# A change to a kernel

A Trainium2 kernel in Tile for eight cores. Each change is traced through the code before it is run; then its result is given, and at the end why.

## The inputs

From the reference program:

~~~python
D_MODEL = 1024
BATCH = 1
SEQ = 512
DEPTH = 2
GRID_W = 64
CTX_LEN = 256
FOUR_GROUPS = 4
FOUR_GROUP_W = D_MODEL // 16
FOUR_WIDTH = FOUR_GROUPS * FOUR_GROUP_W
RET_HEADS = 4
RET_HEAD_DIM = (3 * D_MODEL // 8) // 4
RET_WIDTH = RET_HEADS * RET_HEAD_DIM
NA_HEADS = 6
NA_HEAD_DIM = (3 * D_MODEL // 8) // 6
NA_WIDTH = NA_HEADS * NA_HEAD_DIM
PROJ_WIDTH = FOUR_WIDTH + 4 * RET_WIDTH + 3 * NA_WIDTH
SPLIT_IDX = (FOUR_WIDTH,
             FOUR_WIDTH + RET_WIDTH,
             FOUR_WIDTH + 2 * RET_WIDTH,
             FOUR_WIDTH + 3 * RET_WIDTH,
             FOUR_WIDTH + 4 * RET_WIDTH,
             FOUR_WIDTH + 4 * RET_WIDTH + NA_WIDTH,
             FOUR_WIDTH + 4 * RET_WIDTH + 2 * NA_WIDTH)
RET_CHUNK = 128
NA_WIN_ROWS = 8
NA_WIN_COLS = 16
NA_QBLOCK_COLS = 16
NA_KBLOCK_COLS = NA_QBLOCK_COLS + NA_WIN_COLS
D_FF = ((8 * D_MODEL // 3 + 255) // 256) * 256
ROPE_BASE = 10000.0
NORM_EPS = 1e-6
NEG_INF = -1e30
_drawn_inputs = setup_float32
def setup_float32(seed: int = 0) -> dict:
    key = jax.random.key(0)
    ks = jax.random.split(key, 20)
    nrm = lambda k, shape, s: jax.random.normal(k, shape, jnp.float32) * s
    gamma0 = 1.0 - 2.0 ** (-5.0 - np.arange(RET_HEADS))
    logit0 = jnp.asarray(np.log(gamma0 / (1.0 - gamma0)).astype(np.float32))
    return {
        "x": nrm(ks[0], (BATCH, SEQ, D_MODEL), 1.0),
        "c": nrm(ks[1], (BATCH, D_MODEL), 1.0),
        "ctx": nrm(ks[2], (BATCH, CTX_LEN, D_MODEL), 1.0),
        "c_ctx": nrm(ks[3], (D_MODEL,), 1.0),
        "w_ada": nrm(ks[4], (DEPTH, D_MODEL, 6 * D_MODEL), 0.5 * D_MODEL ** -0.5),
        "b_ada": nrm(ks[5], (DEPTH, 6 * D_MODEL), 0.01),
        "g_mix": 1.0 + nrm(ks[6], (DEPTH, D_MODEL), 0.05),
        "w_in": nrm(ks[7], (DEPTH, D_MODEL, PROJ_WIDTH), D_MODEL ** -0.5),
        "ret_decay_logit": logit0[None, None, :] + nrm(ks[8], (DEPTH, 2, RET_HEADS), 0.1),
        "ret_norm_g": 1.0 + nrm(ks[9], (DEPTH, RET_WIDTH), 0.05),
        "w_four": nrm(ks[10], (DEPTH, FOUR_WIDTH, FOUR_WIDTH), FOUR_WIDTH ** -0.5),
        "na_rpb": nrm(ks[11], (DEPTH, NA_HEADS, 2 * NA_WIN_ROWS - 1, 2 * NA_WIN_COLS - 1), 0.1),
        "w_out": nrm(ks[12], (DEPTH, D_MODEL, D_MODEL), D_MODEL ** -0.5),
        "g_ffn": 1.0 + nrm(ks[13], (DEPTH, D_MODEL), 0.05),
        "w1": nrm(ks[14], (DEPTH, D_MODEL, D_FF), D_MODEL ** -0.5),
        "w3": nrm(ks[15], (DEPTH, D_MODEL, D_FF), D_MODEL ** -0.5),
        "w2": nrm(ks[16], (DEPTH, D_FF, D_MODEL), D_FF ** -0.5),
        "g_final": 1.0 + nrm(ks[17], (D_MODEL,), 0.05),
    }
def setup_float32(seed=0):
    import zlib
    import numpy as np
    out = dict(_drawn_inputs(seed))
    spreads = {}
    factors = {'b_ada': 3.607, 'g_mix': 2.967, 'ret_norm_g': 6.584, 'na_rpb': 8.0, 'g_ffn': 6.245}
    for name, (base, spread) in spreads.items():
        noise = np.random.default_rng([zlib.crc32(name.encode()), seed]).standard_normal(out[name].shape)
        drawn = base * np.exp(spread * noise) if base else spread * noise
        out[name] = jnp.asarray(drawn.astype(out[name].dtype))
    for name, factor in factors.items():
        out[name] = (out[name] * factor).astype(out[name].dtype)
    return out
def setup_inputs():
    return {k: jnp.asarray(v).astype(jnp.bfloat16) for k, v in setup_float32(0).items()}
~~~

## The kernel

This version passes the check below.

~~~python
import numpy as np
import ml_dtypes
import concourse.bass as bass
from concourse import mybir
from concourse.expressions import s_assert_within, smax, smin
BF = mybir.dt.bfloat16
F32 = mybir.dt.float32
I32 = mybir.dt.int32
ACT = mybir.ActivationFunctionType
ALU = mybir.AluOpType
AX = mybir.AxisListType
G8 = [list(range(8))]
D = 1024
NEG = -1e30
EPS = 1e-6
KS = 96 ** -0.5
def input_shard_spec():
    c8 = ("core_a", "core_b", "hbm")
    return {
        "x": (None, None, c8),
        "ctx": (None, None, c8),
        "w_out": (None, None, c8),
        "w1": (None, None, c8),
        "w3": (None, None, c8),
        "w2": (None, c8, None),
        "g_mix": (None, c8),
        "g_ffn": (None, c8),
        "g_final": (c8,),
    }
def _tables():
    bf = ml_dtypes.bfloat16
    p = np.arange(128)
    ident = np.eye(128)
    tok = np.arange(512)
    nat = (tok % 8) * 64 + tok // 8
    row, col = nat // 64, nat % 64
    inv = 10000.0 ** (-np.arange(24) / 24.0)
    ar, ac = inv[:, None] * row[None], inv[:, None] * col[None]
    cos = np.zeros((128, 512)); sin = np.zeros((128, 512))
    cos[:96] = np.concatenate([np.cos(ar), np.cos(ar), np.cos(ac), np.cos(ac)])
    sin[:96] = np.concatenate([np.sin(ar), np.sin(ar), np.sin(ac), np.sin(ac)])
    perm = np.zeros((128, 128))
    for b in (0, 48):
        for i in range(24):
            perm[b + 24 + i, b + i] = -1.0
            perm[b + i, b + 24 + i] = 1.0
    w = np.arange(64)
    aw = 2 * np.pi * np.outer(w, w) / 64
    cw = np.zeros((128, 128))
    cw[:64, :64] = np.cos(aw); cw[:64, 64:] = -np.sin(aw)
    masks = []
    for j, c0 in ((0, 0), (1, 8), (3, 32)):
        cq = 16 * j + p // 8
        ws = np.clip(cq - 8, 0, 48)
        kc = c0 + np.arange(256) // 8
        masks.append((kc[None] >= ws[:, None]) & (kc[None] < ws[:, None] + 16))
    cb = np.concatenate([ident, perm, cw, cos, sin] + [np.where(m, 3e38, NEG) for m in masks], 1).astype(bf)
    nj = np.stack([nat[kb * 128 + p] for kb in range(4)], 1)
    lj = np.stack([p, p + 128], 1)
    m2 = np.stack([p < 64, p >= 64], 1)
    cf = np.concatenate([ident, nj, lj, m2], 1).astype(np.float32)
    def dft(n, pos):
        a = 2 * np.pi * ((pos[:, None] * pos[None]) % n) / n
        t = np.stack([np.cos(a), np.sin(a)], 1) / np.sqrt(n * 64.0)
        return np.ascontiguousarray(t.reshape(n // 128, 128, 2, n).transpose(1, 0, 2, 3)).astype(bf)
    return cb, cf, dft(512, nat), dft(256, np.arange(256))
def kernel(tc, ins, outs):
    nc = tc.nc
    pid = nc.partition_id()
    from contextlib import ExitStack
    es = ExitStack()
    with es:
        const = es.enter_context(tc.sbuf_pool(name="const", bufs=1))
        wp = es.enter_context(tc.sbuf_pool(name="wp", bufs=1))
        wk = es.enter_context(tc.sbuf_pool(name="wk", bufs=2))
        big = es.enter_context(tc.sbuf_pool(name="big", bufs=1))
        rxp = es.enter_context(tc.sbuf_pool(name="rxp", bufs=3))
        ps = es.enter_context(tc.psum_pool(name="ps", bufs=1))
        _body(tc, nc, ins, outs, pid, const, wp, wk, big, rxp, ps)
def _body(tc, nc, ins, outs, pid, const, wp, wk, big, rxp, ps):
    V, S, P, T = nc.vector, nc.scalar, nc.gpsimd, nc.tensor
    b4 = pid % 4
    isb = pid // 4
    bb = smax(pid, 4) - 4
    hs = bb + bb // 2
    qoff = smin(pid, 4) * 96 + isb * 1152 + hs * 64 + 256
    goff = smin(pid, 4) * 96 + bb * 64 + 1408 - isb * 1792
    qoff = s_assert_within(qoff, 256, 2048)[0]
    goff = s_assert_within(goff, 0, 1696)[0]
    hs = s_assert_within(hs, 0, 4)[0]
    cbn, cfn, dln, dcn = _tables()
    cb = const.tile([128, cbn.shape[1]], BF, name="cb")
    cf = const.tile([128, cfn.shape[1]], F32, name="cf")
    tdl = const.tile([128, 4, 2, 512], BF, name="tdl")
    tdc = const.tile([128, 2, 2, 256], BF, name="tdc")
    ident, perm, cw = cb[:, 0:128], cb[:, 128:256], cb[:, 256:384]
    cosT, sinT = cb[:, 384:896], cb[:, 896:1408]
    msk = lambda v: cb[:, 1408 + 256 * v:1664 + 256 * v]
    identf = cf[:, 0:128]
    nj = lambda kb: cf[:, 128 + kb:129 + kb]
    lj = lambda lb: cf[:, 132 + lb:133 + lb]
    hm = lambda h: cf[:, 134 + h:135 + h]
    onesb = const.tile([128, 128], BF, name="onesb")
    onesf = const.tile([128, 128], F32, name="onesf")
    V.memset(onesb[:], 1.0)
    V.memset(onesf[:], 1.0)
    prow = const.tile([14, 128], BF, name="prow")
    prow2 = const.tile([5, 128], BF, name="prow2")
    P.memset(prow2[:], 0.0)
    ld = nc.sync.dma_start
    la = nc.scalar.dma_start
    cbd = nc.inline_tensor(cbn, name="tab_cb")
    nc_cf = nc.inline_tensor(cfn, name="tab_cf")
    cv = const.tile([128, 2, 8], BF, name="cv")
    la(out=cv[:, 0, :], in_=ins["c"][0].rearrange("(p k) -> p k", k=8))
    la(out=cv[:, 1, :], in_=ins["c_ctx"][:].rearrange("(p k) -> p k", k=8))
    la(out=prow[0:12, :], in_=ins["b_ada"][:, :].rearrange("l (j n) -> (l j) n", j=6)[:, bass.ds(pid * 128, 128)])
    la(out=prow[12:14, :], in_=ins["g_mix"][:, :])
    wada = [wp.tile([128, 8, 6, 128], BF, name=f"wada{l}", tag="wada") for l in range(2)]
    def load_ada(l, j0, j1):
        src = ins["w_ada"][l].rearrange("(p k) (j n) -> p k j n", k=8, j=6)
        return [ld(out=wada[l][:, :, j, :], in_=src[:, :, j, bass.ds(pid * 128, 128)]) for j in range(j0, j1)]
    load_ada(0, 0, 2)
    csil = const.tile([128, 8, 2], BF, name="csil")
    S.activation(csil[:], cv[:].rearrange("p v k -> p k v"), ACT.Silu)
    xin = const.tile([128, 6, 128], BF, name="xin")
    la(out=cb[:, 0:128], in_=cbd[:, 0:128])
    la(out=xin[:, 0:2, :], in_=ins["ctx"][0].rearrange("(t p) f -> p t f", p=128))
    la(out=xin[:, 2:6, :], in_=ins["x"][0].rearrange("(t p) f -> p t f", p=128))
    la(out=cf[:, 128:], in_=nc_cf[:, 128:])
    ld(out=prow2[0:2, :], in_=ins["g_ffn"][:, :])
    ld(out=prow2[2:3, :], in_=ins["g_final"][:].unsqueeze(0))
    ld(out=prow2[3:5, 0:96], in_=ins["ret_norm_g"][:, bass.ds(b4 * 96, 96)])
    dk = const.tile([128, 4], BF, name="dk")
    ld(out=dk[:].rearrange("p (l d) -> p l d", l=2),
       in_=ins["ret_decay_logit"][:, :, bass.ds(b4, 1)].rearrange("l d o -> o l d").broadcast_to([128, 2, 2]))
    ld(out=cf[:, 0:128], in_=nc_cf[:, 0:128])
    win = [wp.tile([128, 8, 4, 128], BF, name=f"win{l}", tag="win") for l in range(2)]
    wo = [wp.tile([128, 8, 128], BF, name=f"wo{l}") for l in range(2)]
    woh = [wp.tile([128, 2, 128], BF, name=f"woh{l}") for l in range(2)]
    wtop = [wp.tile([128, 2, 128], BF, name=f"wtop{l}") for l in range(2)]
    wf = [wp.tile([128, 2, 256], BF, name=f"wf{l}") for l in range(2)]
    w1 = [wp.tile([128, 8, 352], BF, name=f"w1{l}", tag="w1") for l in range(2)]
    w3 = [wp.tile([128, 8, 352], BF, name=f"w3{l}", tag="w3") for l in range(2)]
    w2 = [wp.tile([128, 3, 1024], BF, name=f"w2{l}", tag="w2") for l in range(2)]
    for l in range(2):
        P.memset(wo[l][64:128, 0:4, :], 0.0)
        P.memset(woh[l][:], 0.0)
    FULL, HALF = [0, 2, 3, 5], [1, 4]
    def load_win(l):
        v = ins["w_in"][l].rearrange("(k p) c -> p k c", p=128)
        r = [ld(out=win[l][:, :, j, :], in_=v[:, :, bass.ds(qoff + 384 * j, 128)]) for j in range(3)]
        return r + [ld(out=win[l][:, :, 3, :], in_=v[:, :, bass.ds(goff, 128)])]
    def load_wo(l):
        w = ins["w_out"][l]
        r = [ld(out=wo[l][0:96, 0:4, :], in_=w[256:640, :].rearrange("(h p) c -> p h c", p=96))]
        for i in range(4):
            r.append(ld(out=wo[l][0:64, 4 + i, :], in_=w[640 + 64 * FULL[i]:704 + 64 * FULL[i], :]))
        for i in range(2):
            r.append(ld(out=woh[l][0:64, i, :], in_=w[640 + 64 * HALF[i]:704 + 64 * HALF[i], :]))
        r.append(ld(out=wtop[l][:], in_=w[0:256, :].rearrange("(t p) c -> p t c", p=128)))
        r.append(ld(out=wf[l][:], in_=ins["w_four"][l].rearrange("(t p) c -> p t c", p=128)))
        return r
    def load_ffn(l):
        r = [ld(out=w1[l][:], in_=ins["w1"][l].rearrange("(k p) c -> p k c", p=128))]
        r.append(ld(out=w3[l][:], in_=ins["w3"][l].rearrange("(k p) c -> p k c", p=128)))
        r.append(ld(out=w2[l][:, 0:2, :], in_=ins["w2"][l][0:256, :].rearrange("(t p) c -> p t c", p=128)))
        r.append(ld(out=w2[l][0:96, 2, :], in_=ins["w2"][l][256:352, :]))
        return r
    erow = const.tile([128, 2, 2, 288], BF, name="erow")
    zer = const.tile([128, 1152], BF, name="zer")
    P.memset(zer[:], 0.0)
    rown = nc.dram_tensor("rpbown", [2, 2, 15, 32], BF)
    rscr = nc.dram_tensor("rpbscr", [128, 1152], BF)
    lp = nc.gpsimd.dma_start
    lp(out=rown[:, :, :, 31:32], in_=zer[0:60, 0:1])
    for l in range(2):
        lp(out=rown[l, :, :, 0:31], in_=ins["na_rpb"][l][bass.ds(hs, 2), :, :])
    lp(out=rscr[:, :], in_=zer[:])
    for i in range(4):
        lp(out=bass.AP(rscr, i * 288 + 1, [[9217, 16], [1152, 8], [1, 256]]),
           in_=bass.AP(rown, i * 480 + 7 * 32, [[0, 16], [-32, 8], [1, 256]]))
    lp(out=erow[:].rearrange("p l h t -> p (l h t)"), in_=rscr[:, :])
    load_win(0)
    dep = mybir.DependencyInfo(mybir.DependencyClass.Sync, mybir.DependencyReason.DATA)
    def late_loads(gate):
        q = [ld(out=cb[:, 128:], in_=cbd[:, 128:])]
        q.append(ld(out=tdc[:], in_=nc.inline_tensor(dcn, name="tab_dc")[:, :, :, :]))
        q += load_wo(0)
        q += load_ada(0, 2, 4)
        q.append(ld(out=tdl[:], in_=nc.inline_tensor(dln, name="tab_dl")[:, :, :, :]))
        q += load_ada(0, 4, 6)
        q += load_ffn(0)
        for x in q:
            tc.add_manual_dep(x.ins, gate.ins.name, dep, reason="pace")
    def late_loads1(gate):
        q = load_ada(1, 0, 2) + load_ada(1, 4, 6) + load_win(1) + load_ada(1, 2, 4) + load_wo(1) + load_ffn(1)
        for i, x in enumerate(q):
            tc.add_manual_dep(x.ins, (gate if i < 2 else q[i - 2]).ins.name, dep, reason="pace")
    lnk = const.tile([128, 1], F32, name="lnk")
    P.memset(lnk[:], float(np.log(KS)))
    rowp = const.tile([128, 512], F32, name="rowp")
    delta = const.tile([128, 1280], F32, name="delta")
    P.iota(rowp[:], [[1, 64], [64, 8]], base=0, channel_multiplier=0, allow_small_or_imprecise_dtypes=True)
    P.iota(delta[:, 0:896], [[1, 112], [64, 8]], base=-48, channel_multiplier=0, allow_small_or_imprecise_dtypes=True)
    P.iota(delta[:, 896:1280], [[1, 384]], base=-128, channel_multiplier=-1, allow_small_or_imprecise_dtypes=True)
    P.tensor_scalar(delta[:, 0:896], delta[:, 0:896], nj(0), None, ALU.subtract)
    Bp = [big.tile([128, 2, 3, 384], BF, name=f"Bp{l}") for l in range(2)]
    for l in range(2):
        P.memset(Bp[l][:, :, :, 0:64], NEG)
        P.memset(Bp[l][:, :, :, 320:384], NEG)
    junk = const.tile([128, 1], F32, name="junk")
    def table(f):
        S.activation(junk[:], lnk[:], f)
    def mm(name="mm"):
        return ps.tile([128, 512], F32, name="pmm", tag="mm", bufs=4)
    def po():
        return ps.tile([128, 512], F32, name="pso", tag="o", bufs=2)
    def pt(dt=F32):
        n = 512 if dt == F32 else 1024
        return ps.tile([128, n], dt, name="pst", tag="t", bufs=2)
    def rsqrt(out, in_, n, scale):
        x, y, a, t, m = [wk.tile([128, 4], I32 if i == 1 else F32, name=f"rq{i}", bufs=3)[:, 0:n] for i in range(5)]
        V.tensor_scalar(x, in_, scale, EPS, ALU.mult, ALU.add)
        V.tensor_scalar(y, x.bitcast(I32), -0.5, 1597463007.0, ALU.mult, ALU.add)
        yf = y.bitcast(F32)
        V.tensor_tensor(a, yf, yf, ALU.mult)
        V.tensor_scalar(m, yf, 0.375, None, ALU.mult)
        V.tensor_tensor(t, a, x, ALU.mult)
        V.scalar_tensor_tensor(a, t, -10.0 / 3.0, t, ALU.add, ALU.mult)
        V.scalar_tensor_tensor(out, a, 5.0, m, ALU.add, ALU.mult)
    trig = []
    def exchange(*xs):
        with tc.collective(replica_groups=G8, shared_outs=[x[1] for x in xs], sems=len(xs)) as cc:
            inc = []
            for (kind, dst, src, _), r in zip(xs, cc.sems):
                kw = {"repeat": "R p f -> S p R f"} if kind == "g" else {"rearrange": "R p S f -> S p R f"}
                inc.append(cc.remote_dma_broadcast_einops(dst, src, remote_sem=r, **kw))
                trig.append(cc.last_trigger)
            for (kind, dst, src, _), r, i in zip(xs, cc.sems, inc):
                cc.wait_inc(r, i, acquire=[dst])
        return [x[3] for x in xs]
    pp = const.tile([128, 24], F32, name="pp")
    tp = pt(BF)
    T.transpose(tp[:, 0:14], prow[:], ident[0:14, 0:14])
    V.tensor_copy(pp[:, 0:14], tp[:, 0:14])
    ada = [const.tile([128, 6, 2], F32, name=f"ada{l}") for l in range(2)]
    gsm = [const.tile([128, 2], F32, name=f"gsm{l}") for l in range(2)]
    gsf = [const.tile([128, 2], F32, name=f"gsf{l}") for l in range(2)]
    def do_ada(l, j0, j1):
        p = pt()
        for j in range(j0, j1):
            for k in range(8):
                T.matmul(p[:, 2 * j:2 * j + 2], lhsT=wada[l][:, k, j, :], rhs=csil[:, k, :], start=k == 0, stop=k == 7)
        for j in range(j0, j1):
            V.tensor_scalar(ada[l][:, j, :], p[:, 2 * j:2 * j + 2], pp[:, 6 * l + j:6 * l + j + 1], None, ALU.add)
        for (j, gs, gi) in ((1, gsm[l], 12 + l), (4, gsf[l], 14 + l)):
            if j0 <= j < j1:
                V.tensor_scalar(gs[:], ada[l][:, j, :], 1.0, pp[:, gi:gi + 1], ALU.add, ALU.mult)
    do_ada(0, 0, 2)
    xr = const.tile([128, 768], F32, name="xr")
    tx = pt(BF)
    for t in range(6):
        T.transpose(tx[:, t * 128:(t + 1) * 128], xin[:, t, :], ident)
    V.tensor_copy(xr[:, 0:256], tx[:, 0:256])
    for t in range(4):
        cp = V.tensor_copy if t < 2 else S.copy
        cp(xr[:, 256:768].rearrange("p (c r) -> p r c", r=8)[:, 2 * t:2 * t + 2, :],
                      tx[:, 256 + t * 128:384 + t * 128].rearrange("p (r c) -> p r c", r=2))
    CH = [(0, 1), (256, 0), (512, 0)]
    def new_pay():
        return wk.tile([128, 131], F32, name="pay", bufs=3)
    last = []
    def prep_x(c, gs, sh, payf):
        c0, v = CH[c]
        x = xr[:, c0:c0 + 256]
        pay = payf[:].bitcast(BF)
        sq = wk.tile([128, 256], BF, name="sq")
        S.activation(sq[:], x, ACT.Square)
        V.tensor_scalar(pay[:, 0:256], x, gs[:, v:v + 1], None, ALU.mult)
        V.tensor_copy(pay[:, 256:258], sh)
        p = pt()
        for t in range(2):
            T.matmul(p[:, t:t + 1], lhsT=sq[:, t * 128:(t + 1) * 128], rhs=onesb[:, 0:1], start=True, stop=True)
        last.append(V.tensor_copy(payf[:, 129:131], p[:, 0:2]))
    def xX(payf):
        rx = rxp.tile([128, 8, 131], F32, name="rx", bufs=4)
        return "g", rx[:], payf[:], rx
    def xM(c):
        rm = rxp.tile([128, 8, 384], BF, name="rm", bufs=2)
        return "g", rm[:], mixp[c][:], rm
    def xA(snd):
        rr = rxp.tile([128, 8, 256], BF, name="rr", bufs=2)
        return "a", rr[:], snd[:], rr
    def send_x(c, gs, sh):
        payf = new_pay()
        prep_x(c, gs, sh, payf)
        return exchange(xX(payf))[0]
    def stats(rxf, need_rb=True):
        ss = wk.tile([128, 2], F32, name="ss")
        V.tensor_reduce(ss[:], rxf[:, :, 129:131].rearrange("p r t -> p t r"), AX.X, ALU.add)
        rs = wk.tile([128, 2], F32, name="rs", bufs=4)
        rsqrt(rs[:], ss[:], 2, 1.0 / D)
        rb = None
        if need_rb:
            dg = wk.tile([128, 256], F32, name="dg")
            for t in range(2):
                V.tensor_scalar(dg[:, t * 128:(t + 1) * 128], identf, rs[:, t:t + 1], None, ALU.mult)
            p = pt()
            T.matmul(p[:, 0:256], lhsT=onesf[:], rhs=dg[:], start=True, stop=True)
            rb = wk.tile([128, 256], F32, name="rb", bufs=3)
            S.copy(rb[:], p[:, 0:256])
        return rs, rb
    pays = [new_pay() for c in range(3)]
    for c in range(3):
        prep_x(c, gsm[0], ada[0][:, 0, :], pays[c])
    rx1 = exchange(*[xX(p) for p in pays])
    late_loads(trig[2])
    lgt = const.tile([128, 4], F32, name="lgt")
    nlg = const.tile([128, 4], F32, name="nlg")
    ksid = const.tile([128, 128], BF, name="ksid")
    tmp4 = const.tile([128, 4], F32, name="tmp4")
    EL = [big.tile([128, 1280 if l == 0 else 896], BF, name=f"EL{l}") for l in range(2)]
    Dx = [big.tile([128, 2, 512], BF, name=f"Dx{l}") for l in range(2)]
    def decay_setup():
        V.tensor_scalar(ksid[:], ident, KS, None, ALU.mult)
        V.tensor_scalar(tmp4[:], dk[:], -1.0, None, ALU.mult)
        V.tensor_tensor(tmp4[:], tmp4[:], dk[:], ALU.min)
        a = S.activation(tmp4[:], tmp4[:], ACT.Exp)
        tc.add_manual_dep(a.ins, last[2].ins.name, dep, reason="order")
        tp2 = pt(BF)
        T.transpose(tp2[:, 0:5], prow2[:], ident[0:5, 0:5])
        V.tensor_copy(pp[:, 14:19], tp2[:, 0:5])
        S.activation(tmp4[:], tmp4[:], ACT.Ln, bias=1.0)
        V.tensor_scalar(lgt[:], dk[:], 0.0, None, ALU.min)
        V.tensor_tensor(lgt[:], lgt[:], tmp4[:], ALU.subtract)
        V.tensor_scalar(nlg[:], lgt[:], -1.0, None, ALU.mult)
    def decay_ctx():
        a2 = wk.tile([128, 1280], F32, name="da2", bufs=1)
        V.tensor_scalar(a2[:, 896:1280], delta[:, 896:1280], nlg[:, 1:2], None, ALU.mult)
        V.scalar_tensor_tensor(a2[:, 896:1280], delta[:, 896:1280], lgt[:, 0:1], a2[:, 896:1280], ALU.mult, ALU.min)
        S.activation(EL[0][:, 896:1280], a2[:, 896:1280], ACT.Exp, bias=lnk[:])
        V.tensor_tensor(EL[0][:, 1024:1152], EL[0][:, 1024:1152], ksid[:], ALU.add)
    def decay(l):
        lf, lb_ = lgt[:, 2 * l:2 * l + 1], lgt[:, 2 * l + 1:2 * l + 2]
        nlf, nlb = nlg[:, 2 * l:2 * l + 1], nlg[:, 2 * l + 1:2 * l + 2]
        n = 896
        bi = wk.tile([128, 2, 2], F32, name="dbi")
        b5 = wk.tile([128, 1], F32, name="db5")
        l2 = cf[:, 132:134]
        V.tensor_scalar(bi[:, 0, :], l2, -1.0, 256.0, ALU.mult, ALU.add)
        V.tensor_scalar(bi[:, 0, :], bi[:, 0, :], lf, None, ALU.mult)
        V.tensor_scalar(bi[:, 1, :], l2, lb_, None, ALU.mult)
        V.tensor_scalar(b5[:], lb_, 512.0, None, ALU.mult)
        a2 = wk.tile([128, 1280], F32, name="da2", bufs=1)
        V.tensor_scalar(a2[:, 0:n], delta[:, 0:n], nlb, None, ALU.mult)
        V.scalar_tensor_tensor(a2[:, 0:n], delta[:, 0:n], lf, a2[:, 0:n], ALU.mult, ALU.min)
        S.activation(bi[:], bi[:], ACT.Exp, bias=lnk[:])
        e1 = wk.tile([128, 512], F32, name="de1", bufs=1)
        e2 = wk.tile([128, 512], F32, name="de2", bufs=1)
        S.activation(e1[:], rowp[:], ACT.Exp, scale=lf)
        S.activation(e2[:], rowp[:], ACT.Exp, bias=b5[:], scale=nlb)
        S.activation(EL[l][:, 0:896], a2[:, 0:896], ACT.Exp, bias=lnk[:])
        V.tensor_tensor(EL[l][:, 384:512], EL[l][:, 384:512], ksid[:], ALU.add)
        for lb in range(2):
            t = wk.tile([128, 512], F32, name="de3", bufs=1)
            V.tensor_scalar(t[:], e2[:], bi[:, 1, lb:lb + 1], None, ALU.mult)
            V.scalar_tensor_tensor(Dx[l][:, lb, :], e1[:], bi[:, 0, lb:lb + 1], t[:], ALU.mult, ALU.add)
    def bias(l):
        for h in range(2):
            for v, off in ((0, 0), (1, -8), (2, -16)):
                e = erow[:, l, h, off + 16:off + 272].rearrange("p (r t) -> p t r", r=8)
                V.scalar_tensor_tensor(Bp[l][:, h, v, 64:320].rearrange("p (t r) -> p t r", r=8), e, 8.0,
                                       msk(v).rearrange("p (t r) -> p t r", r=8), ALU.mult, ALU.min)
    def fold(l):
        wft = wk.tile([128, 2, 256], BF, name="wft")
        tq = pt(BF)
        for i in range(2):
            for j in range(2):
                T.transpose(tq[:, (j * 2 + i) * 128:(j * 2 + i + 1) * 128], wf[l][:, i, j * 128:(j + 1) * 128], ident)
        V.tensor_copy(wft[:].rearrange("p j i -> p (j i)"), tq[:, 0:512])
        pf = mm()
        for g in range(4):
            for j in range(2):
                T.matmul(pf[64:128, g * 128:(g + 1) * 128], lhsT=wft[:, j, g * 64:(g + 1) * 64], rhs=wtop[l][:, j, :],
                         start=j == 0, stop=j == 1)
        V.tensor_copy(wo[l][64:128, 4:8, :].rearrange("p g c -> p (g c)"), pf[64:128, :])
    qT = big.tile([128, 768], BF, name="qT")
    kT = big.tile([128, 768], BF, name="kT")
    gT = big.tile([128, 768], BF, name="gT")
    vt = big.tile([128, 6, 130], BF, name="vt")
    P.memset(vt[:, :, 0:1], 1.0)
    P.memset(vt[:, :, 129:130], 1.0)
    mixp = [big.tile([128, 384], BF, name=f"mixp{c}") for c in range(3)]
    for c in range(3):
        P.memset(mixp[c][:], 0.0)
    bcol = [const.tile([128, 4, 2], F32, name=f"bcol{l}") for l in range(2)]
    vb = [const.tile([128, 2, 128], F32, name=f"vb{l}") for l in range(2)]
    dests = {0: qT, 1: kT, 3: gT}
    def inproj(l, c, rx, done):
        c0, v = CH[c]
        rs, rb = stats(rx)
        rx = rx[:].bitcast(BF)
        js = [1] if (l == 1 and c == 0) else [1, 0, 3]
        for j in js:
            n = 256 if j in done else 258
            p = mm()
            for k in range(8):
                T.matmul(p[:, 0:n], lhsT=win[l][:, k, j, :], rhs=rx[:, k, 0:n], start=k == 0, stop=k == 7)
            if j not in done:
                done.add(j)
                S.copy(bcol[l][:, j, :], p[:, 256:258])
            t = wk.tile([128, 256], F32, name="ipt")
            V.tensor_tensor(t[:], p[:, 0:256], rb[:], ALU.mult)
            S.activation(dests[j][:, c0:c0 + 256], t[:], ACT.Identity, bias=bcol[l][:, j, v:v + 1])
        if c == 0:
            p = mm()
            for vv in range(2):
                for k in range(8):
                    T.matmul(p[:, vv * 128:(vv + 1) * 128], lhsT=rx[:, k, 256 + vv:257 + vv].broadcast_to([128, 128]),
                             rhs=win[l][:, k, 2, :], start=k == 0, stop=k == 7)
            V.tensor_copy(vb[l][:].rearrange("p a b -> p (a b)"), p[:, 0:256])
        for t in range(2):
            p = mm()
            for k in range(8):
                T.matmul(p[:, 0:128], lhsT=rx[:, k, t * 128:(t + 1) * 128], rhs=win[l][:, k, 2, :], start=k == 0, stop=k == 7)
            V.scalar_tensor_tensor(vt[:, c0 // 128 + t, 1:129], p[:, 0:128], rs[:, t:t + 1], vb[l][:, v, :], ALU.mult, ALU.add)
    def rope(c):
        c0, q0 = c * 256, (c - 1) * 256
        for src, dst in ((kT, kr), (qT, qr)):
            p = mm()
            T.matmul(p[0:96, 0:256], lhsT=perm[0:96, 0:96], rhs=src[0:96, c0:c0 + 256], start=True, stop=True)
            a = wk.tile([128, 256], BF, name="ra")
            b = wk.tile([128, 256], BF, name="rb2")
            V.tensor_tensor(a[0:96, :], src[0:96, c0:c0 + 256], cosT[0:96, q0:q0 + 256], ALU.mult)
            V.tensor_tensor(b[0:96, :], p[0:96, 0:256], sinT[0:96, q0:q0 + 256], ALU.mult)
            V.tensor_tensor(dst[0:96, q0:q0 + 256], a[0:96, :], b[0:96, :], ALU.add)
    qr = big.tile([128, 512], BF, name="qr")
    kr = big.tile([128, 512], BF, name="kr")
    def ret(l, c):
        c0 = c * 256
        sg = wk.tile([128, 256], BF, name="sg")
        S.activation(sg[0:96, :], gT[0:96, c0:c0 + 256], ACT.Silu)
        W = wk.tile([128, 6, 256], BF, name="W")
        if c:
            u = slice((c - 1) * 256, c * 256)
            keys = [(kT[0:96, lb * 128:(lb + 1) * 128], Dx[l][:, lb, u], lb) for lb in range(2)]
            keys += [(kr[0:96, kb * 128:(kb + 1) * 128], EL[l][:, 384 - 128 * kb + (c - 1) * 256:640 - 128 * kb + (c - 1) * 256], 2 + kb) for kb in range(4)]
            qq = qr[0:96, u]
        else:
            keys = [(kT[0:96, lb * 128:(lb + 1) * 128], EL[l][:, 1024 - 128 * lb:1280 - 128 * lb], lb) for lb in range(2)]
            qq = qT[0:96, 0:256]
        for n in range(0, len(keys), 2):
            p = mm()
            i = keys[n][2]
            for m in range(2):
                T.matmul(p[:, m * 256:(m + 1) * 256], lhsT=keys[n + m][0], rhs=qq, start=True, stop=True)
            for m in range(2):
                V.tensor_tensor(W[:, i + m, :], p[:, m * 256:(m + 1) * 256], keys[n + m][1], ALU.mult)
        ss = wk.tile([128, 2], F32, name="rss")
        rs = wk.tile([128, 2], F32, name="rrs")
        os = []
        for t in range(2):
            o = po()
            os.append(o)
            for n, (_, _, i) in enumerate(keys):
                T.matmul(o[:, 0:96], lhsT=W[:, i, t * 128:(t + 1) * 128], rhs=vt[:, i, 1:97],
                         start=n == 0, stop=n == len(keys) - 1)
            j = wk.tile([128, 96], BF, name="rjunk")
            S.activation(j[:], o[:, 0:96], ACT.Square, accum_out=ss[:, t:t + 1])
        rsqrt(rs[:], ss[:], 2, 1.0 / 96)
        for t in range(2):
            on = wk.tile([128, 96], BF, name="ron")
            S.activation(on[:], os[t][:, 0:96], ACT.Copy, scale=rs[:, t:t + 1])
            tq = pt(BF)
            T.transpose(tq[0:96, 0:128], on[:], ident)
            V.scalar_tensor_tensor(mixp[c][0:96, t * 128:(t + 1) * 128], tq[0:96, 0:128],
                                   pp[0:96, 17 + l:18 + l], sg[0:96, t * 128:(t + 1) * 128], ALU.mult, ALU.mult)
    KT = {0: [0, 1], 1: [0, 1, 2], 2: [1, 2, 3], 3: [2, 3]}
    WS = {0: 0, 1: 64, 2: 192, 3: 256}
    qz = big.tile([128, 2, 768], BF, name="qz")
    def qsplit(c):
        for h in range(2):
            V.tensor_scalar(qz[:, h, c * 256:(c + 1) * 256], qT[:, c * 256:(c + 1) * 256], hm(h), None, ALU.mult)
    def na(l, c, par):
        fl = par
        lat = c > 0
        for h, jj in ((fl, 0), (fl, 1), (1 - fl, par)):
            q = qz[:, h, c * 256 + jj * 128:c * 256 + (jj + 1) * 128]
            j = 2 * (c - 1) + jj
            p = mm()
            n = 0
            if lat:
                n = 256
                var = {0: 0, 1: 1, 2: 1, 3: 2}[j]
                T.matmul(p[:, 0:256], lhsT=q, rhs=kT[:, 256 + WS[j]:512 + WS[j]], start=True, stop=False)
                T.matmul(p[:, 0:256], lhsT=ident, rhs=Bp[l][:, h, var, 64:320], start=False, stop=True)
            T.matmul(p[:, n:n + 256], lhsT=q, rhs=kT[:, 0:256], start=True, stop=True)
            m = wk.tile([128, 1], F32, name="nm", bufs=3)
            V.tensor_reduce(m[:], p[:, 0:n + 256], AX.X, ALU.max, negate=True)
            dg = wk.tile([128, 128], BF, name="ndg", bufs=3)
            V.tensor_scalar(dg[:], ident, m[:], None, ALU.mult)
            groups = [([(kT[:, lb * 128:(lb + 1) * 128], None, lb) for lb in range(2)])]
            if lat:
                o0 = 64 if j in (0, 3) else 0
                groups.insert(0, [(kT[:, 256 + kt * 128:384 + kt * 128], Bp[l][:, h, var, o0 + i * 128:o0 + i * 128 + 128], 2 + kt)
                                  for i, kt in enumerate(KT[j])])
            tot = sum(len(g) for g in groups)
            cnt = 0
            pts = []
            for g in groups:
                st = mm()
                for i, (kk, bb_, vi) in enumerate(g):
                    d = st[:, i * 128:(i + 1) * 128]
                    T.matmul(d, lhsT=kk, rhs=q, start=True, stop=False)
                    if bb_ is not None:
                        T.matmul(d, lhsT=bb_, rhs=ident, start=False, stop=False)
                    T.matmul(d, lhsT=onesb[:], rhs=dg[:], start=False, stop=True)
                pe = wk.tile([128, 384], BF, name="npe", bufs=4)
                w = 128 * len(g)
                S.activation(pe[:, 0:w], st[:, 0:w], ACT.Exp, scale=0.125)
                pts.append((g, pe))
            o = po()
            for g, pe in pts:
                for i, (kk, bb_, vi) in enumerate(g):
                    va = vt[:, vi, 0:65] if h == 0 else vt[:, vi, 65:130]
                    T.matmul(o[:, 0:65], lhsT=pe[:, i * 128:(i + 1) * 128], rhs=va, start=cnt == 0, stop=cnt == tot - 1)
                    cnt += 1
            rc = wk.tile([128, 1], F32, name="nrc", bufs=3)
            dcol = 0 if h == 0 else 64
            vcol = 1 if h == 0 else 0
            V.reciprocal(rc[:], o[:, dcol:dcol + 1])
            on = wk.tile([128, 64], BF, name="non", bufs=3)
            V.tensor_scalar(on[:], o[:, vcol:vcol + 64], rc[:], None, ALU.mult)
            tq = pt(BF)
            T.transpose(tq[0:64, 0:128], on[:], ident)
            oc = jj * 128 if h == fl else 256
            S.copy(mixp[c][0:64, oc:oc + 128], tq[0:64, 0:128])
    def four(l, lat):
        nt = 4 if lat else 2
        q0 = 256 if lat else 0
        xc = big.tile([128, 4, 128], BF, name="xc")
        p = mm()
        for t in range(nt):
            T.matmul(p[:, t * 128:(t + 1) * 128], lhsT=gT[:, q0 + t * 128:q0 + (t + 1) * 128], rhs=cw, start=True, stop=True)
        S.copy(xc[:, 0:nt, :].rearrange("p t f -> p (t f)"), p[:, 0:nt * 128])
        n = nt * 128
        o = mm()
        tab = tdl if lat else tdc
        for t in range(nt):
            for s in range(2):
                T.matmul(o[64:128, 0:n], lhsT=xc[:, t, s * 64:(s + 1) * 64], rhs=tab[:, t, s, :],
                         start=t == 0 and s == 0, stop=t == nt - 1 and s == 1)
        for c in range(n // 256):
            S.copy(mixp[q0 // 256 + c][64:128, 0:256], o[64:128, c * 256:(c + 1) * 256])
    def arms(fa, fb):
        with tc.If(pid < 4) as cmp:
            fa()
        with cmp.Else():
            with tc.If(pid % 2 < 1) as cmp2:
                fb(0)
            with cmp2.Else():
                fb(1)
    def outproj(l, c, rm, payf):
        c0, v = CH[c]
        p = mm()
        for k in range(8):
            T.matmul(p[:, 0:256], lhsT=wo[l][:, k, :], rhs=rm[:, k, 0:256], start=k == 0, stop=False)
        for h in range(2):
            for par in range(2):
                T.matmul(p[:, par * 128:(par + 1) * 128], lhsT=woh[l][:, h, :], rhs=rm[:, 4 + 2 * h + par, 256:384],
                         start=False, stop=h == 1 and par == 1)
        x = xr[:, c0:c0 + 256]
        V.scalar_tensor_tensor(x, p[:, 0:256], ada[l][:, 2, v:v + 1], x, ALU.mult, ALU.add)
        prep_x(c, gsf[l], ada[l][:, 3, :], payf)
    fb = [const.tile([128, 6, 2], F32, name=f"fb{l}") for l in range(2)]
    MT = [(0, 128), (128, 128), (256, 96)]
    def up(l, c, rx, first, act):
        c0, v = CH[c]
        rs, rb = stats(rx)
        rx = rx[:].bitcast(BF)
        n = 258 if first else 256
        for m, (f0, fw) in enumerate(MT):
            pr = []
            for i, w in enumerate((w1[l], w3[l])):
                p = mm()
                for k in range(8):
                    T.matmul(p[0:fw, 0:n], lhsT=w[:, k, f0:f0 + fw], rhs=rx[:, k, 0:n], start=k == 0, stop=k == 7)
                if first:
                    S.copy(fb[l][0:fw, m * 2 + i, :], p[0:fw, 256:258])
                pr.append(p)
            t1 = wk.tile([128, 256], F32, name="t1")
            t3 = wk.tile([128, 256], F32, name="t3")
            s1 = wk.tile([128, 256], F32, name="s1")
            V.tensor_tensor(t1[0:fw, :], pr[0][0:fw, 0:256], rb[0:fw, :], ALU.mult)
            S.activation(s1[0:fw, :], t1[0:fw, :], ACT.Silu, bias=fb[l][0:fw, m * 2, v:v + 1])
            V.tensor_tensor(t3[0:fw, :], pr[1][0:fw, 0:256], rb[0:fw, :], ALU.mult)
            V.scalar_tensor_tensor(act[0:fw, m, :], t3[0:fw, :], fb[l][0:fw, m * 2 + 1, v:v + 1], s1[0:fw, :], ALU.add, ALU.mult)
    def down(l, act, snd):
        for s in range(0, 8, 2):
            p = mm()
            for e in range(2):
                for m, (f0, fw) in enumerate(MT):
                    T.matmul(p[:, e * 256:(e + 1) * 256], lhsT=w2[l][0:fw, m, (s + e) * 128:(s + e + 1) * 128],
                             rhs=act[0:fw, m, :], start=m == 0, stop=m == 2)
            S.copy(snd[:, s:s + 2, :].rearrange("p s f -> p (s f)"), p[:])
    def ffn_reduce(l, c, rr):
        c0, v = CH[c]
        p = mm()
        for k in range(8):
            T.matmul(p[:, 0:256], lhsT=ident, rhs=rr[:, k, :], start=k == 0, stop=k == 7)
        x = xr[:, c0:c0 + 256]
        V.scalar_tensor_tensor(x, p[:, 0:256], ada[l][:, 5, v:v + 1], x, ALU.mult, ALU.add)
    def final(c):
        c0, v = CH[c]
        x = xr[:, c0:c0 + 256]
        payf = new_pay()
        pay = payf[:].bitcast(BF)
        sq = wk.tile([128, 256], BF, name="sq")
        xg = wk.tile([128, 256], BF, name="xg")
        S.activation(sq[:], x, ACT.Square)
        V.tensor_scalar(xg[:], x, pp[:, 16:17], None, ALU.mult)
        p = pt()
        for t in range(2):
            T.matmul(p[:, t:t + 1], lhsT=sq[:, t * 128:(t + 1) * 128], rhs=onesb[:, 0:1], start=True, stop=True)
        V.tensor_copy(payf[:, 128:130], p[:, 0:2])
        tq = pt(BF)
        for t in range(2):
            T.transpose(tq[:, t * 128:(t + 1) * 128], xg[:, t * 128:(t + 1) * 128], ident)
        V.tensor_copy(pay[:, 0:256], tq[:, 0:256])
        rff = rxp.tile([128, 8, 131], F32, name="rx", bufs=4)
        exchange(("g", rff[:, :, 0:130], payf[:, 0:130], None))
        rf = rff[:].bitcast(BF)
        ss = wk.tile([128, 2], F32, name="ss")
        V.tensor_reduce(ss[:], rff[:, :, 128:130].rearrange("p r t -> p t r"), AX.X, ALU.add)
        rs = wk.tile([128, 2], F32, name="rs", bufs=4)
        rsqrt(rs[:], ss[:], 2, 1.0 / D)
        ov = outs[0][0].rearrange("(r c) f -> c r f", r=8)
        for t in range(2):
            y = wk.tile([128, 1024], BF, name="y")
            src = rf[:, :, t * 128:(t + 1) * 128]
            V.tensor_scalar(y[:].rearrange("p (r f) -> p r f", r=8), src, rs[:, t:t + 1], None, ALU.mult)
            cc = (c0 - 256 + t * 128) // 8
            nc.sync.dma_start(out=ov[cc:cc + 16, :, :], in_=y[:])
    new_snd = lambda: wk.tile([128, 8, 256], BF, name="snd")
    new_act = lambda: wk.tile([128, 3, 256], BF, name="act")
    done = set()
    decay_setup()
    def pre():
        decay_ctx()
        table(ACT.Silu)
    with tc.If(pid < 4):
        pre()
    inproj(0, 0, rx1[0], done)
    def a0():
        ret(0, 0)
        for c in (1, 2):
            inproj(0, c, rx1[c], done)
            rope(c)
        decay(0)
    def b0(par):
        table(ACT.Exp)
        qsplit(0)
        four(0, False)
        na(0, 0, par)
        for c in (1, 2):
            inproj(0, c, rx1[c], done)
            qsplit(c)
        bias(0)
    arms(a0, b0)
    (rm0,) = exchange(xM(0))
    late_loads1(trig[-1])
    pay0, pay1 = new_pay(), new_pay()
    def mid1():
        do_ada(0, 2, 6)
        fold(0)
        outproj(0, 0, rm0, pay0)
    def a1():
        ret(0, 1)
        mid1()
    def b1(par):
        table(ACT.Exp)
        na(0, 1, par)
        four(0, True)
        mid1()
    arms(a1, b1)
    rx3 = {}
    rx3[0], rm1 = exchange(xX(pay0), xM(1))
    act0, snd0 = new_act(), new_snd()
    def a2():
        table(ACT.Silu)
        ret(0, 2)
        outproj(0, 1, rm1, pay1)
        up(0, 0, rx3[0], True, act0)
        decay(1)
    def b2(par):
        table(ACT.Exp)
        na(0, 2, par)
        outproj(0, 1, rm1, pay1)
        up(0, 0, rx3[0], True, act0)
        bias(1)
    arms(a2, b2)
    rx3[1], rm2 = exchange(xX(pay1), xM(2))
    table(ACT.Silu)
    down(0, act0, snd0)
    do_ada(1, 0, 2)
    do_ada(1, 4, 6)
    pay2, payn = new_pay(), new_pay()
    outproj(0, 2, rm2, pay2)
    rr0, rx3[2] = exchange(xA(snd0), xX(pay2))
    act1, snd1 = new_act(), new_snd()
    up(0, 1, rx3[1], False, act1)
    ffn_reduce(0, 0, rr0)
    prep_x(0, gsm[1], ada[1][:, 0, :], payn)
    down(0, act1, snd1)
    rx1 = {}
    rx1[0], rr1 = exchange(xX(payn), xA(snd1))
    act2, snd2 = new_act(), new_snd()
    up(0, 2, rx3[2], False, act2)
    ffn_reduce(0, 1, rr1)
    pay1 = new_pay()
    prep_x(1, gsm[1], ada[1][:, 0, :], pay1)
    down(0, act2, snd2)
    rx1[1], rr2 = exchange(xX(pay1), xA(snd2))
    done = set()
    inproj(1, 0, rx1[0], done)
    do_ada(1, 2, 4)
    fold(1)
    inproj(1, 1, rx1[1], done)
    ffn_reduce(0, 2, rr2)
    rx1[2] = send_x(2, gsm[1], ada[1][:, 0, :])
    inproj(1, 2, rx1[2], done)
    def a3():
        for c in (1, 2):
            rope(c)
        ret(1, 1)
    def b3(par):
        table(ACT.Exp)
        for c in (1, 2):
            qsplit(c)
        na(1, 1, par)
        four(1, True)
    arms(a3, b3)
    (rm1,) = exchange(xM(1))
    pay1 = new_pay()
    def a4():
        ret(1, 2)
        outproj(1, 1, rm1, pay1)
    def b4_(par):
        table(ACT.Exp)
        na(1, 2, par)
        outproj(1, 1, rm1, pay1)
    arms(a4, b4_)
    rx3[1], rm2 = exchange(xX(pay1), xM(2))
    table(ACT.Silu)
    pay2 = new_pay()
    outproj(1, 2, rm2, pay2)
    (rx3[2],) = exchange(xX(pay2))
    act1, act2, snd1, snd2 = new_act(), new_act(), new_snd(), new_snd()
    up(1, 1, rx3[1], True, act1)
    down(1, act1, snd1)
    (rr1,) = exchange(xA(snd1))
    up(1, 2, rx3[2], False, act2)
    ffn_reduce(1, 1, rr1)
    final(1)
    down(1, act2, snd2)
    (rr2,) = exchange(xA(snd2))
    ffn_reduce(1, 2, rr2)
    final(2)
~~~

## The check

Each version is built for the chip and then run in the instruction-level simulator with its race detector on. The run must end, and the outputs must be finite and agree with the reference within bounds. A version can fail by a data race, a semaphore race, a deadlock, NaN or inf, wrong values, a read of memory that it has not written, or a refusal by the build. The simulator fills memory that was never written with NaN and refuses most reads of bytes that still belong to an earlier tile. Tile gives a tile its slot at its first write; tiles of one tag take their slots in the order in which the code first writes them, while other ready work may be reordered; a deadlock over slots is found when the kernel is built.

## Change 1, to the kernel above

~~~diff
--- before.py
+++ after.py
@@ -172,15 +172,14 @@
     P.memset(zer[:], 0.0)
     rown = nc.dram_tensor("rpbown", [2, 2, 15, 32], BF)
     rscr = nc.dram_tensor("rpbscr", [128, 1152], BF)
-    lp = nc.gpsimd.dma_start
-    lp(out=rown[:, :, :, 31:32], in_=zer[0:60, 0:1])
+    ld(out=rown[:, :, :, 31:32], in_=zer[0:60, 0:1])
     for l in range(2):
-        lp(out=rown[l, :, :, 0:31], in_=ins["na_rpb"][l][bass.ds(hs, 2), :, :])
-    lp(out=rscr[:, :], in_=zer[:])
+        ld(out=rown[l, :, :, 0:31], in_=ins["na_rpb"][l][bass.ds(hs, 2), :, :])
+    ld(out=rscr[:, :], in_=zer[:])
     for i in range(4):
-        lp(out=bass.AP(rscr, i * 288 + 1, [[9217, 16], [1152, 8], [1, 256]]),
+        ld(out=bass.AP(rscr, i * 288 + 1, [[9217, 16], [1152, 8], [1, 256]]),
            in_=bass.AP(rown, i * 480 + 7 * 32, [[0, 16], [-32, 8], [1, 256]]))
-    lp(out=erow[:].rearrange("p l h t -> p (l h t)"), in_=rscr[:, :])
+    ld(out=erow[:].rearrange("p l h t -> p (l h t)"), in_=rscr[:, :])
     load_win(0)
     dep = mybir.DependencyInfo(mybir.DependencyClass.Sync, mybir.DependencyReason.DATA)
     def late_loads(gate):
@@ -205,10 +204,7 @@
     P.iota(delta[:, 0:896], [[1, 112], [64, 8]], base=-48, channel_multiplier=0, allow_small_or_imprecise_dtypes=True)
     P.iota(delta[:, 896:1280], [[1, 384]], base=-128, channel_multiplier=-1, allow_small_or_imprecise_dtypes=True)
     P.tensor_scalar(delta[:, 0:896], delta[:, 0:896], nj(0), None, ALU.subtract)
-    Bp = [big.tile([128, 2, 3, 384], BF, name=f"Bp{l}") for l in range(2)]
-    for l in range(2):
-        P.memset(Bp[l][:, :, :, 0:64], NEG)
-        P.memset(Bp[l][:, :, :, 320:384], NEG)
+    Bp = [big.tile([128, 2, 3, 256], BF, name=f"Bp{l}") for l in range(2)]
     junk = const.tile([128, 1], F32, name="junk")
     def table(f):
         S.activation(junk[:], lnk[:], f)
@@ -370,8 +366,8 @@
         for h in range(2):
             for v, off in ((0, 0), (1, -8), (2, -16)):
                 e = erow[:, l, h, off + 16:off + 272].rearrange("p (r t) -> p t r", r=8)
-                V.scalar_tensor_tensor(Bp[l][:, h, v, 64:320].rearrange("p (t r) -> p t r", r=8), e, 8.0,
-                                       msk(v).rearrange("p (t r) -> p t r", r=8), ALU.mult, ALU.min)
+                V.tensor_tensor(Bp[l][:, h, v, :].rearrange("p (t r) -> p t r", r=8), e,
+                                msk(v).rearrange("p (t r) -> p t r", r=8), ALU.min)
     def fold(l):
         wft = wk.tile([128, 2, 256], BF, name="wft")
         tq = pt(BF)
@@ -389,8 +385,6 @@
     kT = big.tile([128, 768], BF, name="kT")
     gT = big.tile([128, 768], BF, name="gT")
     vt = big.tile([128, 6, 130], BF, name="vt")
-    P.memset(vt[:, :, 0:1], 1.0)
-    P.memset(vt[:, :, 129:130], 1.0)
     mixp = [big.tile([128, 384], BF, name=f"mixp{c}") for c in range(3)]
     for c in range(3):
         P.memset(mixp[c][:], 0.0)
@@ -476,62 +470,52 @@
             T.transpose(tq[0:96, 0:128], on[:], ident)
             V.scalar_tensor_tensor(mixp[c][0:96, t * 128:(t + 1) * 128], tq[0:96, 0:128],
                                    pp[0:96, 17 + l:18 + l], sg[0:96, t * 128:(t + 1) * 128], ALU.mult, ALU.mult)
-    KT = {0: [0, 1], 1: [0, 1, 2], 2: [1, 2, 3], 3: [2, 3]}
+    PC = {0: [(2, 0, 128, 0), (3, 0, 128, 128)], 1: [(3, 0, 128, 64), (2, 64, 128, 0), (4, 0, 64, 192)],
+          2: [(4, 0, 128, 64), (3, 64, 128, 0), (5, 0, 64, 192)], 3: [(4, 0, 128, 0), (5, 0, 128, 128)]}
     WS = {0: 0, 1: 64, 2: 192, 3: 256}
     qz = big.tile([128, 2, 768], BF, name="qz")
     def qsplit(c):
         for h in range(2):
-            V.tensor_scalar(qz[:, h, c * 256:(c + 1) * 256], qT[:, c * 256:(c + 1) * 256], hm(h), None, ALU.mult)
+            V.tensor_scalar(qz[:, h, c * 256:(c + 1) * 256], qT[:, c * 256:(c + 1) * 256], hm(h), 0.125, ALU.mult, ALU.mult)
     def na(l, c, par):
         fl = par
         lat = c > 0
-        for h, jj in ((fl, 0), (fl, 1), (1 - fl, par)):
+        for u, (h, jj) in enumerate(((fl, 0), (fl, 1), (1 - fl, par))):
             q = qz[:, h, c * 256 + jj * 128:c * 256 + (jj + 1) * 128]
             j = 2 * (c - 1) + jj
             p = mm()
             n = 0
+            pieces = []
             if lat:
                 n = 256
                 var = {0: 0, 1: 1, 2: 1, 3: 2}[j]
                 T.matmul(p[:, 0:256], lhsT=q, rhs=kT[:, 256 + WS[j]:512 + WS[j]], start=True, stop=False)
-                T.matmul(p[:, 0:256], lhsT=ident, rhs=Bp[l][:, h, var, 64:320], start=False, stop=True)
+                T.matmul(p[:, 0:256], lhsT=ident, rhs=Bp[l][:, h, var, :], start=False, stop=True)
+                pieces += PC[j]
             T.matmul(p[:, n:n + 256], lhsT=q, rhs=kT[:, 0:256], start=True, stop=True)
+            pieces[1:1] = [(lb, 0, 128, n + lb * 128) for lb in range(2)]
             m = wk.tile([128, 1], F32, name="nm", bufs=3)
             V.tensor_reduce(m[:], p[:, 0:n + 256], AX.X, ALU.max, negate=True)
-            dg = wk.tile([128, 128], BF, name="ndg", bufs=3)
-            V.tensor_scalar(dg[:], ident, m[:], None, ALU.mult)
-            groups = [([(kT[:, lb * 128:(lb + 1) * 128], None, lb) for lb in range(2)])]
-            if lat:
-                o0 = 64 if j in (0, 3) else 0
-                groups.insert(0, [(kT[:, 256 + kt * 128:384 + kt * 128], Bp[l][:, h, var, o0 + i * 128:o0 + i * 128 + 128], 2 + kt)
-                                  for i, kt in enumerate(KT[j])])
-            tot = sum(len(g) for g in groups)
-            cnt = 0
-            pts = []
-            for g in groups:
-                st = mm()
-                for i, (kk, bb_, vi) in enumerate(g):
-                    d = st[:, i * 128:(i + 1) * 128]
-                    T.matmul(d, lhsT=kk, rhs=q, start=True, stop=False)
-                    if bb_ is not None:
-                        T.matmul(d, lhsT=bb_, rhs=ident, start=False, stop=False)
-                    T.matmul(d, lhsT=onesb[:], rhs=dg[:], start=False, stop=True)
-                pe = wk.tile([128, 384], BF, name="npe", bufs=4)
-                w = 128 * len(g)
-                S.activation(pe[:, 0:w], st[:, 0:w], ACT.Exp, scale=0.125)
-                pts.append((g, pe))
+            pe = wk.tile([128, 512], BF, name="npe", bufs=2)
+            sm = wk.tile([128, 1], F32, name="nsm", bufs=3)
+            S.activation(pe[:, 0:n + 256], p[:, 0:n + 256], ACT.Exp, bias=m[:], accum_out=sm[:])
+            tq = pt(BF)
+            for i, (vi, r0, r1, w) in enumerate(pieces):
+                i = min(i, 3)
+                T.transpose(tq[r0:r1, i * 128:(i + 1) * 128], pe[:, w:w + r1 - r0], ident)
+            pT = wk.tile([128, 512], BF, name="npT", bufs=2)
+            cp = S.copy if u == 1 else V.tensor_copy
+            cp(pT[:, 0:n + 256], tq[:, 0:n + 256])
+            rc = wk.tile([128, 1], F32, name="nrc", bufs=3)
+            V.reciprocal(rc[:], sm[:])
             o = po()
-            for g, pe in pts:
-                for i, (kk, bb_, vi) in enumerate(g):
-                    va = vt[:, vi, 0:65] if h == 0 else vt[:, vi, 65:130]
-                    T.matmul(o[:, 0:65], lhsT=pe[:, i * 128:(i + 1) * 128], rhs=va, start=cnt == 0, stop=cnt == tot - 1)
-                    cnt += 1
-            rc = wk.tile([128, 1], F32, name="nrc", bufs=3)
-            dcol = 0 if h == 0 else 64
-            vcol = 1 if h == 0 else 0
-            V.reciprocal(rc[:], o[:, dcol:dcol + 1])
+            vo = 1 + 64 * h
+            for i, (vi, r0, r1, w) in enumerate(pieces):
+                ii = min(i, 3)
+                T.matmul(o[:, 0:64], lhsT=pT[r0:r1, ii * 128:(ii + 1) * 128], rhs=vt[r0:r1, vi, vo:vo + 64],
+                         start=i == 0, stop=i == len(pieces) - 1)
             on = wk.tile([128, 64], BF, name="non", bufs=3)
-            V.tensor_scalar(on[:], o[:, vcol:vcol + 64], rc[:], None, ALU.mult)
+            V.tensor_scalar(on[:], o[:, 0:64], rc[:], None, ALU.mult)
             tq = pt(BF)
             T.transpose(tq[0:64, 0:128], on[:], ident)
             oc = jj * 128 if h == fl else 256
~~~

### Trace

1. The diff, hunk by hunk.
   - The `rown`/`rscr`/`erow` DMAs move from `nc.gpsimd` to `nc.sync`, with the same access patterns.
   - `Bp` shrinks from 384 to 256 columns and its pad memsets go.
   - `bias` drops the factor 8 and becomes a `tensor_tensor` min.
   - The ones columns of `vt` (0 and 129) lose their memsets.
   - `KT` becomes `PC`, and `qsplit` adds a factor 0.125.
   - `na` takes the exponential of `p` directly, transposes it into a "t" bank, copies it to `pT`, and multiplies by `vt` into an "o" bank. New tags are `nsm` and `npT`; `ndg` goes; `npe` becomes 512 wide with 2 slots.

2. DMAs. Is anything on the sync queue illegal for HWDGE? All operands are BF on both sides, with no cast or accumulate, and plain copies are allowed from SP. Descriptor count: each `rscr` fill has 16*8 runs of 256 elements, far below 65,535 per engine. The last byte reached by i=3 is element 865+15*9217+7*1152+255 = 147439, inside 128*1152 = 147456. `hs` becomes an SP value, as `qoff` already is. The chain `rown` → `rscr` → `erow` needs completion waits because a shared queue does not order a DMA's write before a later DMA's read or write of the same bytes. The tensors and written regions match the old ones, and Tile derives the waits from accesses, not from the issuer. Predecessors are `P.memset(zer[:], 0.0)` and earlier lines, so no cycle appears.

3. Bias. `e` and `msk(v)` are both BF and start at partition 0, so VectorE may take both. The mask holds 3e38 or -1e30, and min gives either the bias or -1e30. Logits were q·k + 8·bias, scaled by 0.125 in Exp. Now `qz` carries 0.125 and the bias has no 8. The 0.125 is exact in bf16, so values agree. `Bp` columns 0:256 equal the old 64:320, and no remaining line reads a pad.

4. `vt` columns 0 and 129. Remaining reads are `vt[:, i, 1:97]` in `ret` and `vo:vo + 64` with `vo` 1 or 65, hence 1:65 or 65:129. `inproj` writes 1:129. No unwritten byte is read.

5. Pieces for c=0. `pieces` is empty, so the slice insert gives (0,0,128,0) and (1,0,128,128). Blocks 0 and 1 of `tq` are written, and `cp` copies 0:256. This case closes cleanly.

6. Pieces for j=0: `PC[0]` with the insert gives tiles 2, 0, 1, 3 with w = 0, 256, 384, 128, in blocks 0 to 3, all full. j=3 is alike with tiles 4, 0, 1, 5; `WS[3]`=256 puts its window on tiles 4 and 5.

7. Pieces for j=1, with window start 64. The list is (3,0,128,64), (0,0,128,256), (1,0,128,384), (2,64,128,0), (4,0,64,192). Window columns 0:64 are latent keys 64..127, the rows 64:128 of tile 2. Columns 64:192 are keys 128..255, tile 3. Columns 192:256 are keys 256..319, rows 0:64 of tile 4. `min(i,3)` puts pieces 3 and 4 into block 3, rows 64:128 and 0:64, so the block is wholly written before `cp`. For j=2 (start 192): tile 4 has keys 256..383 at 64, tile 3 keys 192..255 at 0, tile 5 keys 384..447 at 192. The mapping is right.

8. Transposes. `pe[:, w:w+64]` is 128 by 64 and its output is 64 partitions by 128, BF in a BF tile. Output at partition 64 or 0 is a legal column tile. Two column tiles may share a bank on disjoint partitions, and a bf16 transpose never accumulates, so bit clearing does no harm.

9. Softmax. `m` is the negated maximum of all n+256 columns, now used as `bias=m[:]`. Exponents are at most 0, and -1e30 gives 0. `sm` sums in fp32 and is at least about 1, so `V.reciprocal(rc[:], sm[:])` is finite. The first matmul into `o` has start=True over all 128 output partitions.

10. The matmuls into `o` for j=1. Do pieces 3 and 4 keep the PSUM rules? Piece 3 is `pT[64:128, 384:512]` with `vt[64:128, 2, ...]`: K=64 at row 64. Piece 4 is `pT[0:64, 384:512]` with `vt[0:64, 4, ...]`: K=64 at row 0. Both write `o[:, 0:64]`: the same bank, all four quadrants, 64 fp32 columns. They are adjacent on TensorE, and nothing stands between them but queue order. The Trainium skill's PSUM page states that different row tiles may not access one PSUM bank at the same time, that software must synchronise them, and that from 4 columns the measured result is `PSUM_COLLISION`. Row-tiled matmuls with distinct row groups run concurrently, starting about 4 ns apart.

11. Does some line order them? Between two TensorE instructions Tile gives queue order only, which is not enough across row tiles. Pieces 0 to 2 use all 128 rows, so the conflict is specific to 3 and 4. In the earlier text every accumulating chain used row start 0 (K=96 or 128), so no such pair existed. j=1 and j=2 occur on every neighbourhood core, c=1 with jj=1 and c=2 with jj=0, whenever head and parity select them; h=fl takes both jj, so each core meets it. Whether the simulator models this concurrency is not visible in the printed lines.

12. Space and slots. `Bp` saves 2*6*128*2 = 3072 B. `npe` goes from 3072 to 2048 B and `npT` adds 2048 B. `ndg` drops 768 B. The total shrinks. "t" tiles are used one after another: the first `tq` is read by `cp` before the second `tq` of the same unit, and two slots suffice. The "mm" demand per unit falls from up to three tiles to one. No slot cycle arises.

13. Weighing. Values, initialised bytes, legality and slots all close. The one open fault is step 10's: two adjacent matmuls from row tiles 64 and 0 accumulating into one PSUM bank without a wait, certain to be issued in `na(0, 1, par)`. The forecast is a PSUM bank conflict reported as a race. The doubt is whether the detector treats in-order TensorE writes as ordered; if it does, the version passes.

Verdict before the run: it fails with a data race (chance of passing: 50 in 100).

### Result

The version failed with a data race.

~~~text
concourse.bass_interp.WorkerRaceCondition: Worker process crashed during simulation: 5 (exit code 1), 6 (exit code 1), 7 (exit code 1), 8 (exit code 1)
Worker 5 raised bass_rust.PsumBankConflict: PSUM bank conflict (core 4): PE WRITE(pso_1424) and the earlier PE WRITE(pso_1424) both use PSUM bank 7, partitions 0-31, and nothing orders them: the earlier instruction is PE instruction #461 and engine PE is only synchronized with PE instructions through #437. PSUM collision: two Tensor Engine matmuls from different row tiles (stationary operands at SBUF partitions 64 and 0, tiling mode 64x128) write the same PSUM bank quadrant (partitions 0-127 and 0-127) without ordering. The PE array runs different row tiles of one tiling mode concurrently; on  [cut]
Prior Instruction I-1428 :  PE Matmult out=[dt.float32@pso_1424_set:[[512, 128], [1, 64]]] in=[dt.bfloat16@vt_312_set+50181:[[780, 64], [1, 64]], dt.bfloat16@npT_1420_set+33152:[[512, 64], [1, 128]]] start_tensor_calc=False stop_tensor_calc=False tile_size=(64, 128) tile_position=(64, 0) ldweights=False  update:S[PE_88]++1 layer=timed_kernel
Current Instruction I-1429 :  PE Matmult out=[dt.float32@pso_1424_set:[[512, 128], [1, 64]]] in=[dt.bfloat16@vt_312_set+521:[[780, 64], [1, 64]], dt.bfloat16@npT_1420_set+384:[[512, 64], [1, 128]]] start_tensor_calc=False stop_tensor_calc=True tile_size=(64, 128) tile_position=(0, 0) ldweights=False  update:S[PE_88]++1 layer=timed_kernel
Prior Instruction Traceback:
File "kernel.py", line 79, in kernel
_body(tc, nc, ins, outs, pid, const, wp, wk, big, rxp, ps)
File "kernel.py", line 670, in _body
arms(a1, b1)
File "kernel.py", line 545, in arms
fb(0)
File "kernel.py", line 667, in b1
na(0, 1, par)
File
~~~

## Trying a fix

Step 10 found this: on core 4, I-1428 (tile_position (64, 0)) and I-1429 ((0, 0)) are pieces 3 and 4 of `na(0, 1, par)`, both writing `pso_1424` in bank 7. One full-row matmul over both V halves removes the row tiles, for `j` 1 and 2.

~~~diff
--- before.py
+++ after.py
@@ -511,8 +511,13 @@
             o = po()
             vo = 1 + 64 * h
-            for i, (vi, r0, r1, w) in enumerate(pieces):
-                ii = min(i, 3)
-                T.matmul(o[:, 0:64], lhsT=pT[r0:r1, ii * 128:(ii + 1) * 128], rhs=vt[r0:r1, vi, vo:vo + 64],
-                         start=i == 0, stop=i == len(pieces) - 1)
+            vals = [vt[:, vi, vo:vo + 64] for (vi, _, _, _) in pieces[0:4]]
+            if len(pieces) == 5:
+                vx = wk.tile([128, 64], BF, name="nvx", bufs=2)
+                for vi, r0, r1, w in pieces[3:]:
+                    V.tensor_copy(vx[r0:r1, :], vt[r0:r1, vi, vo:vo + 64])
+                vals[3] = vx[:]
+            for i, va in enumerate(vals):
+                T.matmul(o[:, 0:64], lhsT=pT[:, i * 128:(i + 1) * 128], rhs=va,
+                         start=i == 0, stop=i == len(vals) - 1)
             on = wk.tile([128, 64], BF, name="non", bufs=3)
             V.tensor_scalar(on[:], o[:, 0:64], rc[:], None, ALU.mult)
~~~

Every matmul into `o` now uses rows 0 to 127. Block 3 of `pT` is full, and `nvx` takes rows 64:128 and 0:64 from the V tiles that `PC` names, so the sum is unchanged. `nvx` adds 256 bytes per partition, less than the change freed, and its two slots free after each matmul. The split transposes share row tile 0 and differ only by column. The remaining risk is a fault in later, unreached phases. Chance of passing: 88 in 100.

The patched version passed the check.

The run confirms that the patched version passes the simulator check, layer 1 included; it was not run on a chip. The patch cures the fault: no row-tile pair is left on `o`, rather than a pair with a wait added. It gives up contracting `vt` in place: each five-piece unit makes two VectorE copies into `nvx`, which its last matmul waits for. No hunk of change 1 was run alone, so none of them is proven singly.

## Why change 1 failed

The rule that decides the case is in the message and on the Trainium skill's PSUM page: matmuls from different row tiles of one tiling mode may not write one bank × quadrant unordered, and TensorE queue order does not order them. Before the change, the value matmuls in `na` contracted whole 128-row blocks of `pe` and `vt`, so all sat in one row tile. A chip would be harmed: the page reports error 1004 from 4 fp32 columns per matmul, and these write 64.

The trace in hindsight. Step 10 decided the case and holds: it named the two half-height matmuls that write the same 64 columns of `o`. Step 11 holds in finding that every neighbourhood core meets the pair, and step 13 placed it in `na(0, 1, par)`; the traceback shows that call. The result settles the doubt left open in steps 11 and 13: the detector does model row-tile concurrency and does not accept queue order as ordering. The trace named no second fault, and none showed when the patched version ran to the end. That version leaves the DMA, `bias` and transpose lines that steps 2, 3 and 8 cleared as the change wrote them.

To carry over. When a change puts matmul operands in different row tiles, as when it splits a contraction into slices that start at different SBUF partitions, check whether two TensorE writes from different row tiles of one tiling mode go to one PSUM bank and quadrant, accumulating or not; TensorE queue order does not order them, so they need a wait or an explicit drain between them, a PSUM tile each, or one common row tile.
